# A change to a kernel

A Trainium2 kernel in raw Bass. Each change is traced through the code before it is run; then its result is given, and at the end why.

## The inputs

From the reference program:

~~~python
D_MODEL = 1024
BATCH = 1
SEQ = 256
DEPTH = 1
DEC_BATCH = 8
DEC_SEQ = 16
PAST_LEN = 128
CHUNK = 64
D_POOL = D_MODEL // 2
N_POOL_GROUPS = 4
POOL_GROUP = D_POOL // N_POOL_GROUPS
POOL_WINDOWS = (2, 4, 8, 16)
POOL_HIST = 15
N_HEADS = 8
HEAD_DIM = 64
D_ATTN = N_HEADS * HEAD_DIM
N_IDX_HEADS = 4
IDX_DIM = 64
IDX_SCALE = (IDX_DIM ** -0.5) * (N_IDX_HEADS ** -0.5)
ATTN_SCALE = HEAD_DIM ** -0.5
TOPK_MAX = 256
Q_BLOCK = 32
NUM_BUCKETS = 32
MAX_DISTANCE = 128
N_EXPERTS = 32
TOP_K = 4
D_FF = D_MODEL
SWIGLU_LIMIT = 7.0
SWIGLU_ALPHA = 1.702
MOE_BLOCK = 256
EPS = 1e-6
COL_SIZES = (D_POOL, D_ATTN, D_ATTN, D_ATTN, N_IDX_HEADS * IDX_DIM, IDX_DIM, N_IDX_HEADS, D_MODEL, D_MODEL)
D_IN = D_POOL + 3 * D_ATTN + N_IDX_HEADS * IDX_DIM + IDX_DIM + N_IDX_HEADS + 2 * D_MODEL
kernel_name = 'hybrid_pool_dsa_moe_streaming_step'
_drawn_inputs = setup_inputs
def setup_inputs(seed: int = 0) -> dict:
    key = jax.random.key(seed)
    ks = jax.random.split(key, 24)
    f32 = jnp.float32
    nrm = lambda k, shape, scale=1.0: jax.random.normal(k, shape, f32) * scale
    gain = lambda k, shape: 1.0 + 0.05 * jax.random.normal(k, shape, f32)
    return {
        'x_prompt': nrm(ks[0], (BATCH, SEQ, D_MODEL)),
        'x_sample': nrm(ks[1], (DEC_BATCH, DEC_SEQ, D_MODEL)),
        'cache_k': nrm(ks[2], (DEPTH, DEC_BATCH, PAST_LEN, N_HEADS, HEAD_DIM)),
        'cache_v': nrm(ks[3], (DEPTH, DEC_BATCH, PAST_LEN, N_HEADS, HEAD_DIM)),
        'cache_idx_k': nrm(ks[4], (DEPTH, DEC_BATCH, PAST_LEN, IDX_DIM)),
        'state_pool': nrm(ks[5], (DEPTH, DEC_BATCH, POOL_HIST, D_POOL)),
        'rel_bias': nrm(ks[6], (NUM_BUCKETS, N_HEADS), 0.2),
        'norm1_g': gain(ks[7], (DEPTH, D_MODEL)),
        'w_in': nrm(ks[8], (DEPTH, D_MODEL, D_IN), D_MODEL ** -0.5),
        'q_norm_g': gain(ks[9], (DEPTH, HEAD_DIM)),
        'k_norm_g': gain(ks[10], (DEPTH, HEAD_DIM)),
        'w_pool': nrm(ks[11], (DEPTH, N_POOL_GROUPS, POOL_GROUP, POOL_GROUP), POOL_GROUP ** -0.5),
        'pool_scale': gain(ks[12], (DEPTH, D_POOL)),
        'w_branch_pool': nrm(ks[13], (DEPTH, D_POOL, D_MODEL), D_POOL ** -0.5),
        'w_branch_attn': nrm(ks[14], (DEPTH, D_ATTN, D_MODEL), D_ATTN ** -0.5),
        'w_out': nrm(ks[15], (DEPTH, D_MODEL, D_MODEL), D_MODEL ** -0.5),
        'norm2_g': gain(ks[16], (DEPTH, D_MODEL)),
        'w_router': nrm(ks[17], (DEPTH, D_MODEL, N_EXPERTS), D_MODEL ** -0.5),
        'b_router': nrm(ks[18], (DEPTH, N_EXPERTS), 0.01),
        'w_gate_up': nrm(ks[19], (DEPTH, N_EXPERTS, D_MODEL, 2 * D_FF), D_MODEL ** -0.5),
        'b_gate_up': nrm(ks[20], (DEPTH, N_EXPERTS, 2 * D_FF), 0.02),
        'w_down': nrm(ks[21], (DEPTH, N_EXPERTS, D_FF, D_MODEL), D_FF ** -0.5),
        'b_down': nrm(ks[22], (DEPTH, N_EXPERTS, D_MODEL), 0.02),
    }
def setup_inputs(seed=0):
    import zlib
    import numpy as np
    out = dict(_drawn_inputs(seed))
    spreads = {}
    factors = {'b_gate_up': 5.496, 'b_down': 6.326}
    for name, (base, spread) in spreads.items():
        noise = np.random.default_rng([zlib.crc32(name.encode()), seed]).standard_normal(out[name].shape)
        drawn = base * np.exp(spread * noise) if base else spread * noise
        out[name] = __import__('jax').numpy.asarray(drawn.astype(out[name].dtype))
    for name, factor in factors.items():
        out[name] = (out[name] * factor).astype(out[name].dtype)
    return out
~~~

## The kernel

This version passes the check below. Parts that the changes do not touch are left out, as marked.

~~~python
from contextlib import ExitStack
import concourse.bass as bass
import numpy as np
from concourse import mybir
F32 = mybir.dt.float32
F32R = mybir.dt.float32r
I32 = mybir.dt.int32
ALU = mybir.AluOpType
ACT = mybir.ActivationFunctionType
AX = mybir.AxisListType
P = 128
D = 1024
KC = D // P
SEQ, DEC_B, DEC_S, PAST = 256, 8, 16, 128
NT = (SEQ + DEC_B * DEC_S) // P
TOK = NT * P
H, HD = 8, 64
# ... lines 18 to 23 left out
E, TOPK, FF = 32, 4, 1024
LIMIT, ALPHA = 7.0, 1.702
EPS = 1e-6
# ... lines 27 to 36 left out
SLOTS = 64
# ... lines 38 to 42 left out
PAIRS_E = E // 2
MAXPASS = TOK // SLOTS
BLOCKS = (4, 1, 2, 3, 0, 5, 6, 8, 7)
# ... lines 46 to 49 left out
STREAM = [(b, j, a) for b in range(2) for j in range(6) for a in range(2)]
GU_STEPS = 4
LAST_BANKS = (6, 7, 0, 1, 2, 3)
LAST_SPLIT = (18, 19, 20, 21, 22, 23)
# ... lines 54 to 85 left out
def flip_constants():
    group = np.kron(np.eye(H), np.eye(DEC_S)[::-1])
# ... lines 88 to 91 left out
def build(nc, I, O):
    keep = ExitStack()
    with keep:
        def sem(name):
            return keep.enter_context(nc.semaphore(name))
# ... lines 97 to 127 left out
        score = at("score", 81, [P, NT, 256])
# ... lines 129 to 166 left out
        sq2 = at("sq2", 88, [P, D])
# ... lines 168 to 178 left out
        aT = at("aT", 128, [P, KC, 2 * SLOTS])
# ... lines 180 to 182 left out
        back = at("back", 139, [P, NT, P])
# ... lines 184 to 187 left out
        eps = small[:, 0:1]
# ... lines 189 to 195 left out
        ssx2, rsx2 = small[:, 96:99], small[:, 99:102]
        MX, SM = (77, 102, 77), (85, 110, 85)
        bank = [keep.enter_context(nc.psum_tensor(f"bank{i}", [P, 512], F32)) for i in range(8)]
# ... lines 199 to 202 left out
        def bc(t, off, dims, parts=P, p0=0):
            row = int(np.prod(t.shape[1:]))
            return bass.AP(t, off + p0 * row, [[row, parts]] + [list(d) for d in dims])
        x_in = [sem(f"x_in{t}") for t in range(NT)]
        cst_in, vec_in, idx_in, bias_in, wpool_in = (sem(s) for s in ("cst_in", "vec_in", "idx_in", "bias_in", "wpool_in"))
        gates_sig, bias_set = sem("gates_sig"), sem("bias_set")
# ... lines 209 to 215 stand in the diff
        pe_small, small_out = sem("pe_small"), sem("small_out")
        qk_sums, qk_rms, qk_ready = sem("qk_sums"), sem("qk_rms"), sem("qk_ready")
        qim_ready, scores_done, relu_done, neg_ready = (sem(s) for s in ("qim_ready", "scores_done", "relu_done", "neg_ready"))
        score_ready = sem("score_ready")
        qk_turned, qkt_ready_a, qkt_ready_v = sem("qk_turned"), sem("qkt_ready_a"), sem("qkt_ready_v")
        bias_neg, logits_done, max_ready, exp_done, probs_ready = (sem(s) for s in ("bias_neg", "logits_done", "max_ready", "exp_done", "probs_ready"))
# ... lines 222 to 236 stand in the diff
        out_sem = sem("out_sem")
        out_sem_a = sem("out_sem_a")
        kout = sem("kout")
# ... lines 240 to 247 stand in the diff
            sem(q) for q in ("pick_ready", "pickg_ready", "gathered", "xt_ready"))
        gu_done, gu_copied_a, gu_copied_v, gu_turned, g_ready, sig_ready, gated, a_ready = (
            sem(q) for q in ("gu_done", "gu_copied_a", "gu_copied_v", "gu_turned", "g_ready", "sig_ready", "gated", "a_ready"))
        back_turned, back_ready, down_done, rows_ready, y_part, y_added = (
            sem(q) for q in ("back_turned", "back_ready", "down_done", "rows_ready", "y_part", "y_added"))
        table_set, echain = sem("table_set"), sem("echain")
        V, A, T, G = nc.vector, nc.scalar, nc.tensor, nc.gpsimd
# ... lines 255 to 262 left out
        def last_of(k, part):
            return 4 * ((k - 18) // 2) + 2 * part + k % 2
        def slot_of(k, first):
            q = place(k, first)
            if q in (4, 6, 7):
                r = (4, 6, 7).index(q)
                return ring[:, 2 * r:2 * r + 2, :].rearrange("p a n -> p (a n)")
            if q == DEPTH:
                return opener[:, :]
            return near[:, {5: 4, DEPTH + 1: 5}.get(q, q), :]
# ... lines 273 to 281 left out
        def _(sp):
# ... lines 283 to 287 left out
            def fill(u, src, cols):
                if u >= RING:
                    sp.wait_ge(*freed[u - RING])
                sp.dma_start(ring[:, u % RING, 0:cols].rearrange("p (c n) -> p c n", c=src.shape[1]),
                             src).then_inc(unit_in[u % RING], 16)
            def fill_z(k, halves=(0, 1)):
                win = I["w_in"][0].rearrange("(p c) n -> p c n", c=KC)
                c0, w = block_cols(BLOCKS[k])
                for half in halves:
                    fill(UNIT_OF[k] + half, win[:, 4 * half:4 * half + 4, c0:c0 + w], 4 * w)
            def fill_cache(u, name):
                src = I[name][0].rearrange("b s h d -> s b (h d)")
                for half in range(2):
                    fill(u + half, src[:, 4 * half:4 * half + 4, :], UCOL)
            def fill_branch(u, name):
                src = I[name][0].rearrange("(c p) n -> p c n", p=P)
                for half in range(2):
                    fill(u + half, src[:, 2 * half:2 * half + 2, :], UCOL)
            def load_x(t):
                src = I["x_prompt"][0, t * P:(t + 1) * P, :] if t < 2 else I["x_sample"].rearrange("b s d -> (b s) d")
                sp.dma_start(x[:, t, :], src).then_inc(x_in[t], 16)
# ... lines 309 to 315 left out
            sp.wait_ge(z_out, NT * 4)
            sp.wait_ge(qk_ready, NT)
            sp.dma_start(O[2][0, 0].rearrange("(t p) h d -> p t (h d)", p=P), zqk[:, 0:2, 512:]).then_inc(kout, 16)
            sp.dma_start(O[6][0].rearrange("b s h d -> (b s) (h d)"), zqk[:, 2, 512:]).then_inc(kout, 16)
            sp.dma_start(O[4][0, 0].rearrange("(t p) d -> p t d", p=P), zi[:, 0:2, 256:320]).then_inc(out_sem_a, 16)
            sp.dma_start(O[8][0].rearrange("b s d -> (b s) d"), zi[:, 2, 256:320]).then_inc(out_sem_a, 16)
            sp.dma_start(O[3][0, 0].rearrange("(t p) h d -> p t (h d)", p=P), zv[:, 0:2, :]).then_inc(out_sem_a, 16)
            sp.dma_start(O[7][0].rearrange("b s h d -> (b s) (h d)"), zv[:, 2, :]).then_inc(out_sem_a, 16)
            fill_cache(KC_U, "cache_k")
            fill_z(6)
            sp.wait_ge(z_out, NT * 5)
            sp.dma_start(O[5][0, 0], zu[P - HIST:P, 1, :]).then_inc(kout, 16)
            for b in range(DEC_B):
                sp.dma_start(O[9][0, b], zu[DEC_S * b + 1:DEC_S * (b + 1), 2, :]).then_inc(kout, 16)
# ... lines 330 to 334 left out
            src = I["w_out"][0].rearrange("(p c) n -> p c n", c=KC)
            for q in range(4):
                n, h = divmod(q, 2)
                fill(WO_U + q, src[:, 4 * h:4 * h + 4, 512 * n:512 * n + 512], UCOL)
            gu_t, dn_t = I["w_gate_up"].tensor, I["w_down"].tensor
            def source(k, group, part=0, size=SCOL):
                b, j, a = STREAM[k]
                if j < GU_STEPS:
                    return bass.AP(gu_t, group * (4 * D * 2 * FF) + ((2 * b + a) * (D * 2 * FF) + 2 * j * 2 * FF + part * size),
                                   [[KC * 2 * FF, P], [1, size]])
                return bass.AP(dn_t, group * (4 * FF * D) + ((2 * b + a) * (FF * D) + (j - GU_STEPS) * (FF // 2) * D + part * size),
                               [[4 * D, P], [1, size]])
# ... lines 347 to 352 stand in the diff
            sp.wait_ge(out_sem_a, 64)
            for k in (0, 1, 2, 3):
                load(k, 0, True)
            sp.wait_ge(ba_done, 2 * NT)
            load(5, 0, True)
            sp.wait_ge(mixt_turned, 2 * NT)
            load(6, 0, True)
            sp.wait_ge(res_done, NT)
            load(7, 0, True)
# ... lines 362 to 368 stand in the diff
            sp.wait_ge(bgu_turned, 1)
            load(4, 0, True)
            for part in range(2):
                if part == 0:
                    sp.wait_ge(row_used, 1)
                else:
                    sp.wait_ge(unit_used, 2)
                for k in (PREFETCH, PREFETCH + 1):
                    load_part(k, 0, True, part, slot_in[place(k, True)])
            for k in range(PREFETCH + 2, LOADS):
                before = HOMES.index(k - PREFETCH) if k < PREFETCH + DEPTH else k - DEPTH
                sp.wait_ge(unit_used, before + 1)
                load(k, 0, True)
            sp.wait_ge(route_ready, 1)
            turns = turns_of(sp)
            with sp.Fori(0, turns) as i:
                for k in range(LOADS):
                    sp.wait_ge(unit_used, i * LOADS + (LOADS + k - DEPTH + 1))
                    load(k, (i + 1) % (PAIRS_E // 2), False)
            for k in range(LOADS):
                if k in LAST_SPLIT and k % 2 == 0:
                    continue
                sp.wait_ge(unit_used, turns * LOADS + (LOADS + k - DEPTH + 1))
# ... lines 392 to 400 stand in the diff
                dst = O[0][0, t * P:(t + 1) * P, cols] if t < 2 else O[1].rearrange("b s d -> (b s) d")[:, cols]
                sp.wait_ge(x_done, q + 1)
                sp.dma_start(dst, x[:, t, cols]).then_inc(out_sem, 16)
            sp.wait_ge(out_sem, 16 * 2 * NT)
        @block.gpsimd
        def _(pool):
            G.memset(qim[:], 0.0).then_inc(zeros_set, 1)
# ... lines 408 to 414 left out
            for n, name in enumerate(("q_norm_g", "k_norm_g")):
                pool.dma_start(qkg[:, n, :], bass.AP(I[name].tensor, 0, [[0, P], [1, HD]])).then_inc(vec_in, 16)
            pool.dma_start(wr[:], I["w_router"][0].rearrange("(p c) e -> p c e", c=KC)).then_inc(wr_in, 16)
            pool.dma_start(brow[:], bass.AP(I["b_router"].tensor, 0, [[0, P], [1, E]])).then_inc(wr_in, 16)
# ... lines 419 to 424 left out
            pool.dma_start(biasP[:], bass.AP(scratch, P - 1, [[NREL - 1, P], [P * NREL, H], [1, 256]])).then_inc(bias_in, 16)
            for h in range(H):
                pool.dma_start(bS0[16 * h:16 * h + 16, :],
                               bass.AP(scratch, h * P * NREL + P - 1, [[NREL - 1, DEC_S], [1, PAST + DEC_S]])).then_inc(bias_in, 16)
# ... lines 429 to 437 left out
            G.memset(qblk[:], 0.0).then_inc(zeros_set, 1)
            pool.wait_ge(qk_ready, NT)
            G.memset(ext[:, :, 0:HIST], 0.0).then_inc(zeros_set, 1)
# ... lines 441 to 444 left out
            for h in range(H):
                pool.dma_start(logits[0][DEC_S * h:DEC_S * (h + 1), :, :],
                               bass.AP(neg_rows, 0, [[2 * P, DEC_S], [DEC_S * 2 * P, DEC_B], [1, 2 * P]])).then_inc(neg_in, 16)
# ... lines 448 to 451 left out
            pool.wait_ge(zeros_set, 3)
# ... lines 453 to 463 left out
        def _(act):
            act.dma_start(cst[:], I["c_keep"]).then_inc(cst_in, 16)
            act.dma_start(g1[:], I["norm1_g"][0].rearrange("(p c) -> p c", c=KC)).then_inc(cst_in, 16)
            def square_sum(t):
                act.wait_ge(x_in[t], 16)
                if t:
                    act.wait_ge(sumsq_done, t)
                A.activation(square[:], x[:, t, :], ACT.Square, accum_out=ssx[:, t:t + 1]).then_inc(sumsq_done, 1)
            act.wait_ge(cst_in, 32)
            for t in range(NT):
                act.wait_ge(ht_turned, 2 * t + 2)
                for c in range(4):
                    last = A.activation(hT[:, 4 + c, t * P:(t + 1) * P], bank[HT_BANKS[t] + 1][:, c * P:(c + 1) * P],
                                        ACT.Copy, scale=g1[:, 4 + c:5 + c])
# ... lines 478 to 484 stand in the diff
                n = BLOCKS[k]
                c0, w = block_cols(n)
                act.wait_ge(z_done, NT * k + t + 1)
                src = z_bank(k, t)
                rs = rsx[:, t:t + 1]
                if n == 0:
                    last = A.activation(zu[:, t, :], src[:, 0:w], ACT.Copy, scale=rs)
                elif n in (1, 2):
                    last = A.activation(zqk[:, t, 512 * (n - 1):512 * n], src[:, 0:w], ACT.Copy, scale=rs)
                elif n == 3:
                    last = A.activation(zv[:, t, :], src[:, 0:w], ACT.Copy, scale=rs)
                elif n == 4:
                    A.activation(zi[:, t, :], src[:, 0:GATE0 - ZI0], ACT.Copy, scale=rs)
                    last = A.activation(sg[:, t, 0:c0 + w - GATE0], src[:, GATE0 - c0:w], ACT.Copy, scale=rs)
                else:
                    last = A.activation(sg[:, t, c0 - GATE0:c0 + w - GATE0], src[:, 0:w],
                                        ACT.Copy if n in (5, 6) else ACT.Sigmoid, scale=rs)
                last.then_inc(z_out, 1)
            def cache_keys_out(part):
                act.wait_ge(pe_small, part + 1)
                A.activation(ikcT[:, 4 * part:4 * part + 4, :], bank[7 - part][:, :].rearrange("p (b s) -> p b s", b=4),
                             ACT.Copy).then_inc(small_out, 1)
# ... lines 507 to 521 left out
            A.activation(bvec[:], bank[7][0:H, 0:NREL], ACT.Copy).then_inc(small_out, 1)
            act.wait_ge(pe_small, 4)
            A.activation(qiT[:, :, 0:2 * P].rearrange("p c (t q) -> p t c q", t=2),
                         bank[6][:, :].rearrange("p (t c q) -> p t c q", t=2, c=2), ACT.Copy).then_inc(small_out, 1)
            act.wait_ge(pe_small, 5)
            A.activation(qiT[:, :, 2 * P:], bank[7][:, 0:2 * P].rearrange("p (c q) -> p c q", c=2), ACT.Copy)
            A.activation(ikT[:, 0:2 * P], bank[7][:, 2 * P:], ACT.Copy).then_inc(small_out, 1)
            z_evict(1, 1)
            act.wait_ge(pe_small, 6)
            A.activation(ikT[:, 2 * P:], bank[6][:, 0:P], ACT.Copy).then_inc(small_out, 1)
# ... lines 532 to 540 left out
            A.activation(biasS[:, P:].rearrange("p (b i) -> p b i", b=DEC_B),
                         bc(bS0, P, [(0, DEC_B), (1, DEC_S)]), ACT.Copy).then_inc(bias_set, 1)
            act.wait_ge(qk_sums, NT)
            A.activation(ssqk, ssqk, ACT.Sqrt, bias=eps, scale=1.0 / HD).then_inc(qk_rms, 1)
# ... lines 545 to 550 left out
            def softmax_exp(t):
# ... lines 552 to 554 left out
                for h in range(8):
                    last = A.activation(l[:, h, 0:nk], l[:, h, 0:nk], ACT.Exp, bias=small[:, MX[t] + h:MX[t] + h + 1],
                                        accum_out=small[:, SM[t] + h:SM[t] + h + 1])
                last.then_inc(exp_done, 1)
            def probs_out(dst, m, b, count):
                act.wait_ge(p_turned, count)
                A.activation(dst[:, 4 * m:4 * m + 4, :], bank[b][:, :].rearrange("p (c q) -> p c q", c=4),
                             ACT.Copy).then_inc(p_out_a, 1)
# ... lines 563 to 574 left out
            for g in range(NG):
                act.wait_ge(u_turned, g + 1)
                b = bank[2 + g]
                A.activation(ext[:, g, HIST:HIST + SEQ], b[:, 0:SEQ], ACT.Copy).then_inc(ext_ready, 1)
                seg = ext[:, g, HIST + SEQ:].rearrange("p (b r) -> p b r", b=DEC_B)
                A.activation(seg[:, :, HIST:], b[:, SEQ:TOK].rearrange("p (b i) -> p b i", b=DEC_B), ACT.Copy).then_inc(ext_ready, 1)
                A.activation(seg[:, :, 0:HIST], b[:, TOK:TOK + DEC_B * HIST].rearrange("p (b r) -> p b r", b=DEC_B), ACT.Copy).then_inc(ext_ready, 1)
            def cache_turned_out(r):
                for m in range(4):
                    act.wait_ge(ks_turned, 4 * r + m + 1)
                    if r and m == 0:
                        act.wait_ge(logits_done, 3)
                    A.activation(kTs[:, m, :, :], bank[2 + m][:, :].rearrange("p (c s) -> p c s", c=4),
                                 ACT.Copy).then_inc(ks_out, 1)
# ... lines 589 to 605 left out
            for g in range(NG):
                act.wait_ge(pool_done, g + 1)
                A.activation(poolT[:, g, :], bank[2 + g][:, 0:TOK], ACT.Copy, scale=pscale[:, g:g + 1]).then_inc(pool_ready, 1)
# ... lines 609 to 613 left out
            act.dma_start(g2row[:], bass.AP(I["norm2_g"].tensor, 0, [[0, P], [1, D]])).then_inc(g2_in, 16)
            for t in range(NT):
                act.dma_start(y[E * t:E * t + E, :], I["b_down"][0]).then_inc(bdn_in, 16)
            def mixed_out(t):
                for hf in range(2):
                    act.wait_ge(mixt_turned, 2 * t + hf + 1)
                    A.activation(mixT[:, 4 * hf:4 * hf + 4, t * P:(t + 1) * P],
# ... lines 621 to 629 stand in the diff
                             ACT.Copy).then_inc(x1t_a, 1)
            mixed_out(0)
# ... lines 632 to 635 left out
            x1_out(0)
            second_sum(1)
# ... lines 638 to 644 stand in the diff
            A.activation(table, eps, ACT.Exp)
            def choice_exp(t):
                act.wait_ge(top_ready, 1 + t // 2)
                A.activation(rt[:, 1, t * E:(t + 1) * E], rt[:, 0, t * E:(t + 1) * E], ACT.Exp,
                             bias=small[:, 68 + t:69 + t]).then_inc(rexp_done, 1)
            def gathered_out(n, half):
                act.wait_ge(gathered, 2 * n + (half + 1))
                A.activation(xT[:, 4 * half:4 * half + 4, :], bank[6 + half][:, :].rearrange("p (c s) -> p c s", c=4),
                             ACT.Copy).then_inc(xt_ready, 1)
# ... lines 654 to 656 left out
            A.activation(bguT[:, :, :].rearrange("p e c -> p c e"),
                         bank[5][:, :].rearrange("p (c e) -> p c e", c=16), ACT.Copy).then_inc(bgu_out, 1)
            for half in range(2):
                act.wait_ge(gathered_early, half + 1)
                A.activation(xT[:, 4 * half:4 * half + 4, :], bank[6 + half][:, :].rearrange("p (c s) -> p c s", c=4),
                             ACT.Copy).then_inc(xt_early, 1)
            choice_exp(2)
            act.wait_ge(gt_turned, 1)
            A.activation(back[0:NT * E, 0, :], bank[4][0:NT * E, 0:P], ACT.Copy).then_inc(back_ready, 1)
            act.wait_ge(bdn_in, 16 * NT)
            act.sem_inc(rows_ready, 2)
            def turn(it, lap, b, final):
                def nth(per, add):
                    return it * (2 * per) + (2 * per * lap + b * per + add)
                for q, done in ((0, 1), (1, 3), (3, 4)):
                    act.wait_ge(gu_done, nth(4, done))
                    A.activation(gu[:, 512 * q:512 * q + 512], bank[q][:, :], ACT.Copy).then_inc(gu_copied_a, 1)
                act.wait_ge(table_set, nth(1, 1))
                for h in range(2):
                    act.wait_ge(g_ready, nth(2, h + 1))
                    A.activation(aT[:, 4 * h:4 * h + 4, :], tg[:, 4 * h:4 * h + 4, :], ACT.Sigmoid, scale=ALPHA).then_inc(sig_ready, 1)
                    if not final:
# ... lines 679 to 685 stand in the diff
                A.activation(table, eps, ACT.Sigmoid).then_inc(table_set, 1)
            for b in range(2):
                table_load()
                turn(0, 0, b, False)
# ... lines 690 to 699 left out
        def _(dve):
            count = [0]
            def step(ins):
# ... lines 703 to 710 stand in the diff
                V.tensor_tensor(hT[:, 0:4, t * P:(t + 1) * P], bank[HT_BANKS[t]][:, :].rearrange("p (c q) -> p c q", c=4),
                                bc(g1, 0, [(1, 4), (0, P)]), ALU.mult).then_inc(ht_ready_v, 1)
            dve.wait_ge(rms_done, 1)
            V.reciprocal(rsx, rsx).then_inc(rs_ready, 1)
            dve.wait_ge(small_out, 6)
            dve.wait_ge(zeros_set, 1)
# ... lines 717 to 719 left out
            def score_tile(t):
# ... lines 721 to 724 left out
                s = score[:, t, 0:nk]
# ... lines 726 to 732 left out
            def select(s, nk, k, out_gt, out_eq, out_prefix):
                src = s
                rounds = (k + 7) // 8
                for r in range(rounds):
                    step(V.max(thr, src))
                    if r < rounds - 1:
                        dst = (top_a if r % 2 == 0 else top_b)[:, 0:nk]
                        step(V.match_replace(dst, thr, src, FILL))
                        src = dst
# ... lines 742 to 821 left out
            dve.wait_ge(zeros_set, 2)
# ... lines 823 to 843 left out
            probs_out(2, 2, 9)
            probs_out(3, 3, 10)
# ... lines 846 to 852 stand in the diff
                                  bank[bb][64 * half:64 * half + 64, :].rearrange("p (b c n) -> p b c n", b=4, c=PAIRS)[
                                      :, :, :, 16 * half:16 * half + 16]).then_inc(att_ready, 1)
            for m in range(2 * NT):
                t, n = divmod(m, 2)
# ... lines 857 to 862 left out
            for m in range(2 * NT):
                t, n = divmod(m, 2)
                lo_, hi_ = 512 * n, 512 * n + 512
                dve.wait_ge(ba_done, m + 1)
                step(V.tensor_tensor(mix_a[:], bank[BA_BANKS[m]][:, :], sg[:, t, D + lo_:D + hi_], ALU.mult))
# ... lines 868 to 874 stand in the diff
                                       rsx2[:, t:t + 1], g2row[:, :].rearrange("p (q c) -> p q c", c=KC), ALU.mult, ALU.mult).then_inc(h2_ready, 1)
            def add_out(m):
                n, t = divmod(m, NT)
# ... lines 878 to 880 left out
            def x1_out(t):
                dve.wait_ge(x1_turned, 2 * t + 2)
                V.tensor_copy(x1T[t][:, 4:8, :], bank[X1_BANKS[t] + 1][:, :].rearrange("p (c q) -> p c q", c=4)).then_inc(x1t_v, 1)
# ... lines 884 to 891 left out
            add_out(5)
# ... lines 893 to 901 stand in the diff
            V.memset(rt[:, 5, 0:E], 0.0)
            def tiles(ap):
                return ap.rearrange("p (t e) -> p t e", e=E)
            def choose(t0, t1):
                n, c = t1 - t0, slice(t0 * E, t1 * E)
                dve.wait_ge(route_done, t1)
                for t in range(t0, t1):
                    last = V.scalar_tensor_tensor(lg[:, t * E:(t + 1) * E], bank[ROUTE_BANKS[t]][:, t * E:(t + 1) * E], rsx2[:, t:t + 1],
# ... lines 910 to 938 left out
            def moved_on(n, pair):
                here = bc(rank, pair * 2, [(E, NT), (1, 2)])
                V.tensor_scalar(here, here, -float(SLOTS), None, ALU.add).then_inc(rank_moved, 1)
                dve.wait_ge(rank_moved, n + 1)
# ... lines 943 to 951 left out
            dve.wait_ge(pick_early, 1)
            dve.wait_ge(pick_ready, 1)
            moved_on(0, 0)
            def add_rows(value, t, h, b, done):
                dve.wait_ge(y_part, value)
# ... lines 957 to 978 left out
            def turn(it, lap, b, group, following, final, opening=False):
                def nth(per, add):
                    return it * (2 * per) + (2 * per * lap + b * per + add)
                def chain(ins, value):
                    ins.then_inc(echain, 1)
                    dve.wait_ge(echain, nth(6, value))
# ... lines 985 to 988 left out
                dve.wait_ge(pick_ready, nth(1, 1))
                V.tensor_tensor(pickg[:], pick[:], bc(gate, pair * 2, [(E, NT), (1, 2), (0, SLOTS)]),
                                ALU.mult).then_inc(pickg_ready, 1)
                if not final:
                    dve.wait_ge(pickg_ready, nth(1, 1))
                    pick_slots(nth(1, 1), following)
                dve.wait_ge(gu_done, nth(4, 2))
                V.tensor_copy(gu[:, FF:FF + 512], bank[2][:, :]).then_inc(gu_copied_v, 1)
                for h in range(2):
                    g, u, s = (m[:, 4 * h:4 * h + 4, :] for m in (tg, tu, aT))
                    dve.wait_ge(gu_turned, nth(4, 2 * h + 1))
# ... lines 1000 to 1003 left out
                    dve.wait_ge(gu_turned, nth(4, 2 * h + 2))
# ... lines 1005 to 1008 left out
                    dve.wait_ge(g_ready, nth(2, h + 1))
                    V.scalar_tensor_tensor(u, u, 1.0, g, ALU.add, ALU.mult).then_inc(gated, 1)
                    dve.wait_ge(gated, nth(2, h + 1))
# ... lines 1012 to 1019 stand in the diff
            turn(0, 0, 0, 0, 1, False, opening=True)
            turn(0, 0, 1, 0, 2, False)
            dve.wait_ge(route_ready, 1)
            turns = turns_of(dve)
            with dve.Fori(0, turns) as i:
                group = (i + 1) % (PAIRS_E // 2)
                turn(i, 1, 0, group, group * 2 + 1, False)
                turn(i, 1, 1, group, (i + 2) % (PAIRS_E // 2) * 2, False)
            turn(turns, 1, 0, PAIRS_E // 2 - 1, PAIRS_E - 1, False)
# ... lines 1029 to 1035 stand in the diff
            def turn_x(t):
                pe.wait_ge(x_in[t], 16)
# ... lines 1038 to 1045 left out
            def z_tile(k, t, c0=0, c1=KC):
# ... lines 1047 to 1188 left out
            def turn_cache(r):
                unit_wait(pe, KC_U + r)
                for m in range(4):
# ... lines 1192 to 1194 left out
                    last.then_inc(ks_turned, 1)
# ... lines 1196 to 1232 left out
            last.then_inc(pv_done, 1)
            z_tile(7, 1)
# ... lines 1235 to 1241 stand in the diff
                pe.wait_ge(d_ready, g + 1)
                T.matmul(bank[2 + g][:, 0:SEQ], wpool[:, g, :], d[:, HIST:HIST + SEQ], start=True, stop=True)
# ... lines 1244 to 1248 left out
            def branch(m, src, u0, b):
                t, n = divmod(m, 2)
                for c in range(4):
                    o = (c % 2) * D + 512 * n
                    last = T.matmul(bank[b][:, :], src[:, c, t * P:(t + 1) * P], ring[:, (u0 + c // 2) % RING, o:o + 512],
# ... lines 1254 to 1295 left out
            def turn_x1(t):
                pe.wait_ge(x1_ready, NT + 1 + t)
                for hf in range(2):
                    for q in range(4):
                        last = T.transpose(bank[X1_BANKS[t] + hf][:, q * P:(q + 1) * P], x[:, t, 4 * hf + q::KC], ident)
                    last.then_inc(x1_turned, 1)
# ... lines 1302 to 1329 left out
            def turn_biases(first, end):
                for c in range(first, end):
                    c0 = 512 * (c // 4) + c % 4
# ... lines 1333 to 1337 left out
            def ranks_of(t0, t1, b):
                pe.wait_ge(sel_ready, 1 + t0 // 2)
                c0, c1 = t0 * E, t1 * E
# ... lines 1341 to 1378 left out
            def turn(it, lap, b, first, final):
                def nth(per, add):
                    return it * (2 * per) + (2 * per * lap + b * per + add)
# ... lines 1382 to 1386 left out
                def combine():
# ... lines 1388 to 1391 left out
                    for q in range(6):
# ... lines 1393 to 1399 left out
                        T.matmul(bank[4 + (q + 2) % 4][:, :], weights, rows, start=True, stop=True).then_inc(y_part, 1)
                def turn_back(q):
                    for c in range(4):
                        c0 = 512 * q + c
# ... lines 1404 to 1406 left out
                if not opening:
                    pe.wait_ge(back_ready, nth(1, 1))
                for j in range(GU_STEPS):
                    if j == 0:
                        pe.wait_ge(xt_ready, nth(2, 1))
                    k = 12 * b + 2 * j
                    split = final and k in LAST_SPLIT
# ... lines 1414 to 1416 left out
                    for r in range(2):
                        if split:
                            for a in range(2):
                                pe.wait_ge(last_in[last_of(k + a, r)], 16)
                        w = 2 * j + r
                        if w == 4:
                            pe.wait_ge(xt_ready, nth(2, 2))
                        for n in range(4) if w < KC - 1 else (0, 2, 1, 3):
# ... lines 1425 to 1428 left out
                            if w == KC - 1:
                                last.then_inc(gu_done, 1)
                                if n == 1:
                                    pe.wait_ge(gu_copied_a, nth(3, 1))
# ... lines 1433 to 1440 left out
                    if j == (1 if opening else 0):
                        pe.wait_ge(xt_ready, nth(2, 2))
                        combine()
                pe.wait_ge(gu_copied_v, nth(1, 1))
                turn_back(2)
                pe.wait_ge(gu_done, nth(4, 4))
                pe.sem_inc(unit_used, 2)
                if not final:
                    pe.wait_ge(pick_ready, nth(1, 2))
                    pe.wait_ge(y_added, nth(6, 6))
                    gather(0)
                pe.wait_ge(gu_copied_a, nth(3, 2))
                turn_back(1)
                pe.wait_ge(gu_copied_a, nth(3, 3))
                turn_back(3)
                if not final:
                    gather(1)
# ... lines 1458 to 1469 stand in the diff
                            for a in range(2):
                                last = T.matmul(bank[4 + n][64 * a:64 * a + 64, :], aT[:, 4 * h + c, 64 * a:64 * a + 64],
                                                slot_of(k + a, first)[:, D * c + 512 * n:D * c + 512 * n + 512],
                                                start=(h == 0 and c == 0), stop=(h == 1 and c == 3))
                            if h == 1 and c == 3:
                                last.then_inc(down_done, 1)
                    if h == 0:
                        last.then_inc(unit_used, 2)
                        pe.wait_ge(pickg_ready, nth(1, 1))
# ... lines 1479 to 1481 left out
                if not final:
# ... lines 1483 to 1497 stand in the diff
            turns = turns_of(pe)
# ... lines 1499 to 1505 left out
_OUTS = [(1, SEQ, D), (DEC_B, DEC_S, D), (1, 1, SEQ, H, HD), (1, 1, SEQ, H, HD), (1, 1, SEQ, ID), (1, 1, HIST, D_POOL),
# ... lines 1507 to 1522 left out
~~~

## The check

Each version is built for the chip and then run in the instruction-level simulator with its race detector on. The run must end, and the outputs must be finite and agree with the reference within bounds. A version can fail by a data race, a semaphore race, a deadlock, NaN or inf, wrong values, a read of memory that it has not written, or a refusal by the build. The simulator fills memory that was never written with NaN and refuses most reads of bytes that still belong to an earlier tile.

## Change 1, to the kernel above

~~~diff
--- before.py
+++ after.py
@@ -209,7 +209,7 @@
         mask_in, hist_in, bvec_out, relb_in = (sem(s) for s in ("mask_in", "hist_in", "bvec_out", "relb_in"))
         bdn_in, bgu_in, wr_in = (sem(s) for s in ("bdn_in", "bgu_in", "wr_in"))
         unit_in = [sem(f"unit_in{s}") for s in range(RING)]
-        eps_set, zeros_set = sem("eps_set"), sem("zeros_set")
+        first_set, zeros_set = sem("first_set"), sem("zeros_set")
         sumsq_done, rms_done, rs_ready = sem("sumsq_done"), sem("rms_done"), sem("rs_ready")
         ht_turned, ht_ready_a, ht_ready_v = sem("ht_turned"), sem("ht_ready_a"), sem("ht_ready_v")
         z_done, z_out = sem("z_done"), sem("z_out")
@@ -222,15 +222,15 @@
         logits_read = sem("logits_read")
         p_turned, p_out_a, p_out_v, pv_done, att_ready = (sem(s) for s in ("p_turned", "p_out_a", "p_out_v", "pv_done", "att_ready"))
         qblk_ready, ks_turned, ks_out = sem("qblk_ready"), sem("ks_turned"), sem("ks_out")
-        attd_ready, attd_turned = sem("attd_ready"), sem("attd_turned")
+        attd_ready = sem("attd_ready")
         u_turned, ext_ready, win_ready, d_ready, pool_done, pool_ready = (sem(s) for s in ("u_turned", "ext_ready", "win_ready", "d_ready", "pool_done", "pool_ready"))
         bp_done, bp_mixed, ba_done = sem("bp_done"), sem("bp_mixed"), sem("ba_done")
         mix_ready, mixt_turned, mixt_ready, res_done, x1_ready = (sem(s) for s in ("mix_ready", "mixt_turned", "mixt_ready", "res_done", "x1_ready"))
-        sumsq2, rms2, h2_ready, x1_turned, x1t_a, x1t_v, route_done = (sem(s) for s in ("sumsq2", "rms2", "h2_ready", "x1_turned", "x1t_a", "x1t_v", "route_done"))
+        h2_ready, x1_turned, x1t_a, x1t_v, route_done = (sem(s) for s in ("h2_ready", "x1_turned", "x1t_a", "x1t_v", "route_done"))
         top_ready, rexp_done, sel_ready, rank_done, count_done, route_ready, gt_turned = (sem(s) for s in ("top_ready", "rexp_done", "sel_ready", "rank_done", "count_done", "route_ready", "gt_turned"))
         bgu_turned, bgu_out = sem("bgu_turned"), sem("bgu_out")
         gates_ready, wr_scaled, prior_ready = sem("gates_ready"), sem("wr_scaled"), sem("prior_ready")
-        warm_set, pick_early = sem("warm_set"), sem("pick_early")
+        pick_early = sem("pick_early")
         gathered_early, xt_early = sem("gathered_early"), sem("xt_early")
         neg_out, neg_in, spread_ready = sem("neg_out"), sem("neg_in"), sem("spread_ready")
         vchain = sem("vchain")
@@ -240,8 +240,8 @@
         g2_in = sem("g2_in")
         last_in = [sem(f"last_in{q}") for q in range(12)]
         row_used = sem("row_used")
-        rs2_ready, gained = sem("rs2_ready"), sem("gained")
-        rank_moved, last_rows, x_done = sem("rank_moved"), sem("last_rows"), sem("x_done")
+        gained = sem("gained")
+        rank_moved, x_done = sem("rank_moved"), sem("x_done")
         slot_in = [sem(f"slot_in{q}") for q in range(DEPTH + 2)]
         unit_used = sem("unit_used")
         pick_ready, pickg_ready, gathered, xt_ready = (
@@ -347,6 +347,12 @@
             def load_part(k, group, first, part, arrival):
                 size = SCOL // 2
                 sp.dma_start(slot_of(k, first)[:, part * size:(part + 1) * size], source(k, group, part, size)).then_inc(arrival, 16)
+            def load_columns(k, group, part, arrival):
+                b, j, a = STREAM[k]
+                src = bass.AP(dn_t, group * (4 * FF * D) + ((2 * b + a) * (FF * D) + (j - GU_STEPS) * (FF // 2) * D + 512 * part),
+                              [[4 * D, P], [D, 4], [1, 512]])
+                sp.dma_start(slot_of(k, False).rearrange("p (c n) -> p c n", c=4)[:, :, 512 * part:512 * part + 512],
+                             src).then_inc(arrival, 16)
             def load(k, group, first):
                 sp.dma_start(slot_of(k, first), source(k, group)).then_inc(slot_in[place(k, first)], 16)
             sp.wait_ge(mix_ready, 2 * NT)
@@ -362,7 +368,7 @@
             sp.wait_ge(res_done, 2 * NT)
             load(8, 0, True)
             sp.wait_ge(route_done, 2)
-            sp.wait_ge(sumsq2, NT)
+            sp.wait_ge(sumsq_done, 2 * NT)
             sp.wait_ge(gained, 1)
             load(9, 0, True)
             sp.wait_ge(route_done, NT)
@@ -392,9 +398,10 @@
                 if k not in LAST_SPLIT:
                     load(k, PAIRS_E // 2 - 1, False)
                 else:
+                    load_last = load_columns if k >= 22 else lambda u, group, part, arrival: load_part(u, group, False, part, arrival)
                     for part in range(2):
                         for a in range(2):
-                            load_part(k - 1 + a, PAIRS_E // 2 - 1, False, part, last_in[last_of(k - 1 + a, part)])
+                            load_last(k - 1 + a, PAIRS_E // 2 - 1, part, last_in[last_of(k - 1 + a, part)])
             for q in range(2 * NT):
                 h, t = divmod(q, NT)
                 cols = slice(512 * h, 512 * h + 512)
@@ -478,7 +485,7 @@
                 last.then_inc(ht_ready_a, 1)
                 square_sum(t)
             act.wait_ge(sumsq_done, NT)
-            act.wait_ge(eps_set, 1)
+            act.wait_ge(first_set, 1)
             A.activation(rsx, ssx, ACT.Sqrt, bias=eps, scale=1.0 / D).then_inc(rms_done, 1)
             act.wait_ge(rs_ready, 1)
             def z_evict(k, t):
@@ -621,9 +628,9 @@
                                  bank[MIXT_BANKS[t] + hf][:, :].rearrange("p (c q) -> p c q", c=4), ACT.Copy).then_inc(mixt_ready, 1)
             def second_sum(t):
                 act.wait_ge(x1_ready, NT + 1 + t)
-                A.activation(sq2[:], x[:, t, :], ACT.Square, accum_out=ssx2[:, t:t + 1]).then_inc(sumsq2, 1)
-                act.wait_ge(sumsq2, t + 1)
-                A.activation(rsx2[:, t:t + 1], ssx2[:, t:t + 1], ACT.Sqrt, bias=eps, scale=1.0 / D).then_inc(rms2, 1)
+                A.activation(sq2[:], x[:, t, :], ACT.Square, accum_out=ssx2[:, t:t + 1]).then_inc(sumsq_done, 1)
+                act.wait_ge(sumsq_done, NT + t + 1)
+                A.activation(rsx2[:, t:t + 1], ssx2[:, t:t + 1], ACT.Sqrt, bias=eps, scale=1.0 / D).then_inc(rms_done, 1)
             def x1_out(t):
                 act.wait_ge(x1_turned, 2 * t + 1)
                 A.activation(x1T[t][:, 0:4, :], bank[X1_BANKS[t]][:, :].rearrange("p (c q) -> p c q", c=4),
@@ -638,7 +645,7 @@
             x1_out(1)
             second_sum(2)
             x1_out(2)
-            act.wait_ge(rs2_ready, 1)
+            act.wait_ge(rs_ready, 2)
             act.wait_ge(gained, 1)
             A.activation(h2[:, 2, :].rearrange("p (c q) -> p q c", c=KC), xg[:, :].rearrange("p (q c) -> p q c", c=KC),
                          ACT.Copy, scale=rsx2[:, 2:3]).then_inc(h2_ready, 1)
@@ -679,7 +686,7 @@
                         gathered_out(nth(1, 1), h)
                 act.wait_ge(back_turned, nth(1, 1))
                 A.activation(back[:], bank[2][:, 0:TOK].rearrange("p (t q) -> p t q", t=NT), ACT.Copy).then_inc(back_ready, 1)
-                for q in range(1 if final else 2):
+                for q in range(2):
                     act.wait_ge(down_done, nth(2, q + 1))
                     A.activation(y[:, 512 * q:512 * q + 512], bank[4 + q][:, :], ACT.Copy).then_inc(rows_ready, 1)
             def table_load():
@@ -703,8 +710,8 @@
                 count[0] += 1
                 ins.then_inc(vchain, 1)
                 dve.wait_ge(vchain, count[0])
-            V.memset(eps, EPS).then_inc(eps_set, 1)
-            V.memset(score[:, 0, :], 0.0).then_inc(warm_set, 1)
+            V.memset(eps, EPS).then_inc(first_set, 1)
+            V.memset(score[:, 0, :], 0.0).then_inc(first_set, 1)
             dve.wait_ge(cst_in, 32)
             for t in range(NT):
                 dve.wait_ge(ht_turned, 2 * t + 1)
@@ -846,7 +853,7 @@
             dve.wait_ge(pv_done, 3)
             for bb in range(2):
                 V.tensor_copy(attD[:, 4 * bb:4 * bb + 4, :], bank[4 + bb][:, :].rearrange("p (b q) -> p b q", b=4)).then_inc(attd_ready, 1)
-            dve.wait_ge(attd_turned, 1)
+            dve.wait_ge(ks_turned, 9)
             for bb in range(2):
                 for half in range(2):
                     V.tensor_copy(bc(attT, 2 * P + 64 * bb, [(DEC_S, 4), (TOK, PAIRS), (1, DEC_S)], 64, 64 * half),
@@ -868,7 +875,7 @@
                 V.tensor_tensor(mixed[:, t, lo_:hi_], mixed[:, t, lo_:hi_], mix_a[:], ALU.add).then_inc(mix_ready, 1)
                 dve.wait_ge(mix_ready, m + 1)
             def second_norm(t):
-                dve.wait_ge(rms2, t + 1)
+                dve.wait_ge(rms_done, t + 2)
                 dve.wait_ge(x1_ready, NT + 1 + t)
                 step(V.reciprocal(rsx2[:, t:t + 1], rsx2[:, t:t + 1]))
                 V.scalar_tensor_tensor(h2[:, t, :].rearrange("p (c q) -> p q c", c=KC), x[:, t, :].rearrange("p (q c) -> p q c", c=KC),
@@ -893,9 +900,9 @@
             dve.wait_ge(x1_ready, 2 * NT)
             V.tensor_tensor(xg[:], x[:, 2, :], g2row[:], ALU.mult).then_inc(gained, 1)
             x1_out(2)
-            dve.wait_ge(rms2, NT)
-            V.reciprocal(rsx2[:, 2:3], rsx2[:, 2:3]).then_inc(rs2_ready, 1)
-            dve.wait_ge(rs2_ready, 1)
+            dve.wait_ge(rms_done, NT + 1)
+            V.reciprocal(rsx2[:, 2:3], rsx2[:, 2:3]).then_inc(rs_ready, 1)
+            dve.wait_ge(rs_ready, 2)
             lg, ex, sel, eq, pre = (rt[:, m, :] for m in range(5))
             ranks = rank[:, :, :].rearrange("p t e -> p (t e)")
             need3 = small[:, 71:74]
@@ -1012,8 +1019,6 @@
                     dve.wait_ge(sig_ready, nth(2, h + 1))
                     V.tensor_tensor(s, u, s, ALU.mult).then_inc(a_ready, 1)
                 if final:
-                    dve.wait_ge(down_done, nth(2, 2))
-                    V.tensor_copy(y[:, 512:1024], bank[5][:, :]).then_inc(last_rows, 1)
                     for q in range(6):
                         h, t = divmod(q, NT)
                         add_rows(nth(6, 6 + q + 1), t, h, LAST_BANKS[q], x_done)
@@ -1029,7 +1034,7 @@
             turn(turns, 1, 1, PAIRS_E // 2 - 1, None, True)
         @block.tensor
         def _(pe):
-            pe.wait_ge(warm_set, 1)
+            pe.wait_ge(first_set, 2)
             for _ in range(9):
                 T.matmul(bank[7][:, 0:P], score[:, 0, 0:P], score[:, 0, P:2 * P], start=True, stop=True)
             pe.wait_ge(cst_in, 32)
@@ -1235,7 +1240,7 @@
             pe.wait_ge(attd_ready, 2)
             for b in range(DEC_B):
                 last = T.transpose(bank[b // 4][:, (b % 4) * P:(b % 4 + 1) * P], attD[:, b, :], ident)
-            last.then_inc(attd_turned, 1)
+            last.then_inc(ks_turned, 1)
             pe.wait_ge(wpool_in, 16)
             for g in range(NG):
                 d = ext1[:, g, :] if g % 2 == 0 else ext2[:, g - 1, :]
@@ -1458,12 +1463,13 @@
                 for h in range(2):
                     pe.wait_ge(a_ready, nth(2, h + 1))
                     k = 12 * b + 8 + 2 * h
-                    split = final
-                    if not split:
+                    if final and h == 1:
+                        break
+                    if not final:
                         for a in range(2):
                             unit_ready(k + a)
                     for c in range(4):
-                        if split and c % 2 == 0:
+                        if final and c % 2 == 0:
                             for a in range(2):
                                 pe.wait_ge(last_in[last_of(k + a, c // 2)], 16)
                         for n in range(2):
@@ -1483,15 +1489,31 @@
                     pe.wait_ge(down_done, nth(2, 2))
                     pe.sem_inc(unit_used, 2)
                 else:
-                    pe.wait_ge(back_ready, nth(1, 2))
-                    for q in range(6):
-                        h, t = divmod(q, NT)
-                        if q == 0:
+                    def columns(n, c0, c1):
+                        for c in range(c0, c1):
+                            for a in range(2):
+                                last = T.matmul(bank[4 + n][64 * a:64 * a + 64, :], aT[:, 4 + c, 64 * a:64 * a + 64],
+                                                slot_of(22 + a, False)[:, D * c + 512 * n:D * c + 512 * n + 512],
+                                                start=False, stop=(c == 3))
+                        if c1 == 4:
+                            last.then_inc(down_done, 1)
+                    def combine_last(n):
+                        for t in range(NT):
+                            T.matmul(bank[LAST_BANKS[NT * n + t]][:, :], back[:, t, :], y[:, 512 * n:512 * n + 512],
+                                     start=True, stop=True).then_inc(y_part, 1)
+                    for n in range(2):
+                        for a in range(2):
+                            pe.wait_ge(last_in[last_of(22 + a, n)], 16)
+                        if n == 0:
+                            columns(0, 0, 4)
+                        else:
+                            columns(1, 0, 2)
+                            pe.wait_ge(back_ready, nth(1, 2))
                             pe.wait_ge(rows_ready, nth(2, 3))
-                        if q == NT:
-                            pe.wait_ge(last_rows, 1)
-                        T.matmul(bank[LAST_BANKS[q]][:, :], back[:, t, :], y[:, 512 * h:512 * h + 512],
-                                 start=True, stop=True).then_inc(y_part, 1)
+                            combine_last(0)
+                            columns(1, 2, 4)
+                            pe.wait_ge(rows_ready, nth(2, 4))
+                            combine_last(1)
             for b in range(2):
                 turn(0, 0, b, True, False)
             pe.wait_ge(route_ready, 1)
~~~

### Trace

1. Hunks in order.
   - Names: `eps_set` and `warm_set` become `first_set`. `attd_turned` goes into `ks_turned`, `sumsq2` into `sumsq_done`, `rms2` into `rms_done`, `rs2_ready` into `rs_ready`. `last_rows` goes away.
   - SP: new `load_columns` (column halves of slots for loads 22 and 23, `last_in[8..11]`), a changed wait on `sumsq_done`, and the choice `load_last`.
   - ACT: waits on `first_set`, `sumsq_done`, `rs_ready`; the final turn copies both banks 4 and 5 into `y`.
   - DVE: two `first_set` increments, `ks_turned` 9, `rms_done` t+2 and NT+1, `rs_ready` 2; the final copy of bank 5 is removed.
   - PE: `first_set` 2; `ks_turned` increment after the `attD` transposes; the final turn breaks at h == 1 and runs `columns` and `combine_last` on banks 4, 5 and `LAST_BANKS`.

2. `first_set`. DVE issues the memset of `eps`, then the memset of `score[:, 0, :]`, each adding 1. Could the score memset satisfy `act.wait_ge(first_set, 1)` before `eps` is written? Both increments are attached to VectorE instructions; the Trainium skill (the PSUM page) says that VectorE's queue is strict FIFO and that an engine-attached update fires on completion. So value 1 means `eps` and value 2 means both. PE waits for 2 before its warm matmuls read `score`. Closed.

3. `sumsq_done` and `rms_done`. Only ACT increments the first: three `square_sum` calls give 1, 2, 3, and `second_sum(t)` gives 4, 5, 6. Its own wait `NT + t + 1` is 4, 5, 6, and SP waits for `2 * NT` = 6. The early waits are t (1, 2) and NT = 3, all before the second group in ACT order. `rms_done` reaches 1 from the `rsx` square root, then 2, 3, 4. `second_norm(0)` waits 2, `second_norm(1)` waits 3, and the last tile waits `NT + 1` = 4. DVE's early wait for 1 precedes these. Each value has one producer.

4. `rs_ready`. DVE gives 1 after `V.reciprocal(rsx, rsx)` and 2 after the reciprocal of `rsx2[:, 2:3]`. ACT waits 1 early, then 2 before it uses `scale=rsx2[:, 2:3]`, and DVE itself waits 2. The steps of `second_norm` use `vchain`, so they do not add. Counts agree.

5. `ks_turned`. `turn_cache(r)` increments once for each of four m. ACT's wait `4 * r + m + 1` runs 1..8 for r = 0, 1, matching the two halves of the key cache. The calls are left out, but the passing ACT waits need eight increments. Can the `attD` increment arrive as one of the first eight? It follows `pv_done` and `attd_ready` on PE, and the decode attention it transposes depends on the turned keys; the TensorE page says that matmuls complete in program order. The ninth is therefore the transposes' own, and DVE's 9 guards banks 0 and 1.

6. `load_columns`. Which loads take it? The loop skips even k in `LAST_SPLIT`, so odd k are 19, 21, 23; only 23 satisfies `k >= 22`, and it loads 22 and 23. For each part, the destination is `slot_of(k, False)` viewed as 4 by 1024, columns 512*part to 512*part+512 of each c. The source is `[[4 * D, P], [D, 4], [1, 512]]` with offset 512*part: partition p gets rows 4p..4p+3. The whole load put row 4p+c at column 1024*c, so the layout is unchanged. Element counts are 128 x 4 x 512 on both sides, and dim 0 steps one partition. Runs are 2 KiB, 4 per partition, so far below the descriptor limit. The lambda passes `u, group, False, part, arrival` in `load_part`'s order for 18..21.

7. Arrival indices. `last_of(22, 0)` = 8, `last_of(23, 0)` = 9, `last_of(22, 1)` = 10, `last_of(23, 1)` = 11. Each receives one DMA's 16, so no two DMAs share a semaphore. PE waits 8 and 9 before `columns(0, ...)`, 10 and 11 before `columns(1, ...)`. Does the part 1 DMA overlap bytes PE reads for n = 0? n = 0 reads 1024c..1024c+511 and part 1 writes 1024c+512..1024c+1023: disjoint. The earlier users of the slots are held off by the unchanged `unit_used` wait for k = 23, which exceeds that for 22.

8. Final down projection. At h = 0, k = 20, banks 4 and 5 get c = 0..3 with `start` at c = 0. At h = 1 PE waits `a_ready` nth(2, 2), then breaks; `columns` reads `aT[:, 4 + c, ...]` with `start=False`. Does the split keep both halves of the sum? n = 0: c 0..3; n = 1: c 0..1, then 2..3. Four steps each, added to the h = 0 partial, for both 64-partition halves. Between the two pieces of n = 1, `combine_last(0)` uses `start=True` in banks 6, 7, 0; the PSUM page says that clearing reaches only the output's own bank and quadrants, so bank 5's bits stay.

9. `down_done` and `rows_ready`. `columns(0, 0, 4)` adds one, `columns(1, 0, 2)` none, `columns(1, 2, 4)` one: nth(2, 1) and nth(2, 2). With ACT's initial `sem_inc(rows_ready, 2)`, its copies bring nth(2, 3) and nth(2, 4), exactly the two PE waits. Cycle? PE waits for the first copy after issuing the columns it needs; ACT waits for the second `down_done`, which PE gives after `combine_last(0)`, needing only nth(2, 3). `back_ready` nth(1, 2) comes from ACT before either copy. The chain advances.

10. Overlaps at the tail. ACT reads bank 4 while PE writes bank 5, then reads bank 5 while PE is at most waiting. Could ACT's second write to `y` meet PE reads? `combine_last(0)` reads columns 0..511, and ACT writes 512..1023; the turn's earlier `combine()` precedes `down_done` on in-order PE. `combine_last(1)` writes banks 1, 2, 3; bank 2's reader, the `back` copy, is closed by `back_ready`. Banks 6 and 7 were last read by DVE's `add_rows`, whose place is partly left out; old code wrote them under the same `a_ready`, `back_ready` and first `rows_ready` waits, all kept.

11. `y_part`. The six new products come as q = 0..2 then 3..5, into `LAST_BANKS[3n + t]`, and DVE waits `nth(6, 6 + q + 1)` with `divmod(q, NT)`. Order and operands agree. Removing DVE's bank 5 copy drops `down_done` as its wait, but each `y_part` follows it where needed.

12. No fault follows from the printed lines. The riskiest access is PE reading the first column halves of loads 22 and 23 while their second halves still land; separate `last_in` semaphores and disjoint columns close it. The forecast is a pass, the remaining doubt being unseen lines that use the merged semaphores.

Verdict before the run: it passes the check (chance of passing: 88 in 100).

### Result

The version passed the check. It also gave the right result on a Trainium2 chip.

## Why change 1 passed

A near version failed with a data race:

~~~text
PsumBankConflict: PSUM bank conflict (core 0): Activation READ(bank5) and the earlier DVE READ(bank5) both use PSUM bank 5, partitions 0-31, and nothing orders them: the earlier instruction is DVE instruction #586 and engine Activation is only synchronized with DVE instructions through #582.
Prior Instruction I-2138 : DVE TensorCopy wait:S[down_done]>=R[DVE_tmp_2118] out=[dt.float32@y_123_set+768:[[1024, 128], [1, 256]]] in=[dt.float32@bank5_set+256:[[512, 128], [1, 256]]]  update:S[last_rows]++1
[cut]
~~~

From that version to this one:

~~~diff
--- before.py
+++ after.py
@@ -242,5 +242,5 @@
         row_used = sem("row_used")
         gained = sem("gained")
-        rank_moved, last_rows, x_done = sem("rank_moved"), sem("last_rows"), sem("x_done")
+        rank_moved, x_done = sem("rank_moved"), sem("x_done")
         slot_in = [sem(f"slot_in{q}") for q in range(DEPTH + 2)]
         unit_used = sem("unit_used")
@@ -689,6 +689,5 @@
                 for q in range(2):
                     act.wait_ge(down_done, nth(2, q + 1))
-                    w = 256 if final and q == 1 else 512
-                    A.activation(y[:, 512 * q:512 * q + w], bank[4 + q][:, 0:w], ACT.Copy).then_inc(rows_ready, 1)
+                    A.activation(y[:, 512 * q:512 * q + 512], bank[4 + q][:, :], ACT.Copy).then_inc(rows_ready, 1)
             def table_load():
                 A.activation(table, eps, ACT.Sigmoid).then_inc(table_set, 1)
@@ -1023,7 +1022,4 @@
                     for q in range(6):
                         h, t = divmod(q, NT)
-                        if q == NT:
-                            dve.wait_ge(down_done, nth(2, 2))
-                            V.tensor_copy(y[:, 768:1024], bank[5][:, 256:512]).then_inc(last_rows, 1)
                         add_rows(nth(6, 6 + q + 1), t, h, LAST_BANKS[q], x_done)
             turn(0, 0, 0, 0, 1, False, opening=True)
@@ -1518,5 +1514,4 @@
                             columns(1, 2, 4)
                             pe.wait_ge(rows_ready, nth(2, 4))
-                            pe.wait_ge(last_rows, 1)
                             combine_last(1)
             for b in range(2):
~~~

The fragile place is the evacuation of bank 5 in the last turn. After `columns(1, 2, 4)` raises `down_done`, ACT alone copies the bank: `for q in range(2):` with `A.activation(y[:, 512 * q:512 * q + 512], bank[4 + q][:, :], ACT.Copy)`. DVE's copy of bank 5 is gone, and `add_rows` then uses only `LAST_BANKS` (6, 7, 0, 1, 2, 3).

The near version split this copy. ACT took columns 0 to 255 (`w = 256 if final and q == 1 else 512`) and DVE took 256 to 511 (`V.tensor_copy(y[:, 768:1024], bank[5][:, 256:512])`). Both waited on the same `down_done` value, and neither waited on the other. The message names that pair: two READs of bank 5, DVE instruction #586, with ACT synchronized only through #582. The disjoint columns do not help. The Trainium skill (the PSUM page) states that two engines may not access one bank and quadrant together, reads against reads included.

Before this change DVE read bank 5 alone in the last turn, since ACT ran `range(1 if final else 2)`. PE is kept apart too: ACT reads bank 5 only after its last product, and bank 4 while PE writes other banks.

The trace in hindsight. Steps 8 to 10 carry the pass: the split sums, the `down_done` and `rows_ready` counts, and bank 5 read only after PE's last product there. Step 11 notes that DVE's copy is removed, but no step asks whether two engines read bank 5 together, which is the fault of the near version; step 12 names the `last_in` column halves as the riskiest access instead.

Step 6 is false in "partition p gets rows 4p..4p+3": loads 22 and 23 have j = 5, so `(j - GU_STEPS) * (FF // 2) * D` starts them at row 512, and the rows are 512 + 4p to 512 + 4p + 3. The layout conclusion stands.

Steps 5 and 10 rest partly on left-out lines (the calls of `turn_cache`, the body of `add_rows`). The run found no fault through the merged semaphores.

To carry over. When a PSUM evacuation moves or is split between ScalarE and VectorE, check that no two engines read the same bank and quadrant unordered, even at disjoint columns.
